# A change to a kernel

A Trainium2 kernel in raw Bass. Each change is traced through the code before it is run; then its result is given, and at the end why.

## The inputs

From the reference program:

~~~python
D_MODEL = 1024
BATCH = 1
SEQ = 512
DEPTH = 1
HEAD_DIM = 64
Q_BLOCK = 128
NSA_Q_HEADS = 8
NSA_KV_GROUPS = 2
NSA_HPG = NSA_Q_HEADS // NSA_KV_GROUPS
CMP_BLOCK = 32
CMP_STRIDE = 16
CMP_HIDDEN = 4 * HEAD_DIM
SLC_BLOCK = 64
N_SELECT = 16
N_LOCAL_FORCED = 2
WIN = 512
DIL_PATTERNS = ((128, 1), (512, 4), (2048, 16))
DIL_HPG = 4
DIL_HEADS = DIL_HPG * len(DIL_PATTERNS)
REL_BUCKETS = 32
REL_MAX_DIST = 2048
N_HEADS_TOTAL = NSA_Q_HEADS + DIL_HEADS
D_FF = 2816
EPS = 1e-6
NEG = -1e30
BIG = 1e30
NSA_Q_W = NSA_Q_HEADS * HEAD_DIM
NSA_KV_W = NSA_KV_GROUPS * HEAD_DIM
DIL_W = DIL_HEADS * HEAD_DIM
PROJ_WIDTHS = (NSA_Q_W, NSA_KV_W, NSA_KV_W, NSA_KV_W, NSA_KV_W, NSA_KV_W, NSA_KV_W,
               3 * NSA_Q_HEADS, DIL_W, DIL_W, DIL_W, D_MODEL, D_MODEL)
PROJ_WIDTH = sum(PROJ_WIDTHS)
BRANCH_A_W = NSA_Q_W
BRANCH_B_W = DIL_HPG * HEAD_DIM
kernel_name = "hybrid_nsa_dilated_macaron_block"
_drawn_inputs = setup_inputs
def setup_inputs(seed: int = 0) -> dict:
    key = jax.random.key(seed)
    ks = jax.random.split(key, 24)
    def w(k, shape, fan_in):
        return jax.random.normal(k, shape, jnp.float32) * fan_in ** -0.5
    def gain(k):
        return 1.0 + 0.05 * jax.random.normal(k, (DEPTH, D_MODEL), jnp.float32)
    L = DEPTH
    return {
        "x": jax.random.normal(ks[0], (BATCH, SEQ, D_MODEL), jnp.float32),
        "ffn1_norm_pre": gain(ks[1]),
        "ffn1_w_gu": w(ks[2], (L, D_MODEL, 2 * D_FF), D_MODEL),
        "ffn1_w_down": w(ks[3], (L, D_FF, D_MODEL), D_FF),
        "ffn1_norm_post": gain(ks[4]),
        "mix_norm_pre": gain(ks[5]),
        "w_in": w(ks[6], (L, D_MODEL, PROJ_WIDTH), D_MODEL),
        "cmp_pos_k": 0.1 * jax.random.normal(ks[7], (L, CMP_BLOCK, HEAD_DIM), jnp.float32),
        "cmp_w1_k": w(ks[8], (L, CMP_BLOCK * HEAD_DIM, CMP_HIDDEN), CMP_BLOCK * HEAD_DIM),
        "cmp_w2_k": w(ks[9], (L, CMP_HIDDEN, HEAD_DIM), CMP_HIDDEN),
        "cmp_pos_v": 0.1 * jax.random.normal(ks[10], (L, CMP_BLOCK, HEAD_DIM), jnp.float32),
        "cmp_w1_v": w(ks[11], (L, CMP_BLOCK * HEAD_DIM, CMP_HIDDEN), CMP_BLOCK * HEAD_DIM),
        "cmp_w2_v": w(ks[12], (L, CMP_HIDDEN, HEAD_DIM), CMP_HIDDEN),
        "w_branch_nsa": w(ks[13], (L, BRANCH_A_W, D_MODEL), BRANCH_A_W),
        "w_branch_dil": w(ks[14], (L, BRANCH_B_W, D_MODEL), BRANCH_B_W),
        "w_out": w(ks[15], (L, D_MODEL, D_MODEL), D_MODEL),
        "mix_norm_post": gain(ks[16]),
        "ffn2_norm_pre": gain(ks[17]),
        "ffn2_w_gu": w(ks[18], (L, D_MODEL, 2 * D_FF), D_MODEL),
        "ffn2_w_down": w(ks[19], (L, D_FF, D_MODEL), D_FF),
        "ffn2_norm_post": gain(ks[20]),
        "rel_bias": 0.1 * jax.random.normal(ks[21], (REL_BUCKETS, N_HEADS_TOTAL), jnp.float32),
    }
def setup_inputs(seed=0):
    import zlib
    import numpy as np
    out = dict(_drawn_inputs(seed))
    spreads = {}
    factors = {'cmp_pos_k': 5.941, 'ffn2_norm_post': 3.745}
    for name, (base, spread) in spreads.items():
        noise = np.random.default_rng([zlib.crc32(name.encode()), seed]).standard_normal(out[name].shape)
        drawn = base * np.exp(spread * noise) if base else spread * noise
        out[name] = __import__('jax').numpy.asarray(drawn.astype(out[name].dtype))
    for name, factor in factors.items():
        out[name] = (out[name] * factor).astype(out[name].dtype)
    return out
~~~

## The kernel

This version passes the check below. Parts that the changes do not touch are left out, as marked.

~~~python
import itertools
import math
import concourse.bass as bass
import numpy as np
from concourse import mybir
F32 = mybir.dt.float32
F32R = mybir.dt.float32r
ALU = mybir.AluOpType
ACT = mybir.ActivationFunctionType
AX_X = mybir.AxisListType.X
P = 128
S, D, F = 512, 1024, 2816
NT = S // P
KD = D // P
KF = F // P
HD = 64
# ... lines 17 to 25 left out
BIGGEST = 3e38
# ... lines 27 to 120 left out
def layer_kernel(nc, x, g1_pre, w1_gu, w1_down, g1_post, gm_pre, w_in, pos_k, cw1_k, cw2_k,
# ... lines 122 to 133 left out
    x_tok = at("x_tok", 0, [NT, D])
    xn_hi = at("xn_hi", 16 * K, [KD, S], F32R)
    xn_lo = at("xn_lo", 32 * K, [KD, S], F32R)
# ... lines 137 to 175 left out
    wg_raw = at("wg_raw", R + 68 * K, [KD, 24])
    wg = at("wg", R + 68 * K + 768, [KD, 48], F32R)
# ... lines 178 to 202 left out
    sig = at("sig", R + 16 * K, [2 * KD, S])
# ... lines 204 to 220 left out
    ident = small("ident", [P])
    stack = small("stack", [HD + 24])
    eps = small("eps", [1])
    gains = small("gains", [3, KD])
# ... lines 225 to 241 left out
    ps = nc.alloc_psum_tensor("ps", [P, 8, S], F32)
# ... lines 243 to 250 left out
    c_dram = nc.dram_tensor("dilated_weights", [S, 8], F32, kind="Internal").ap()
    sem = lambda name: nc.alloc_semaphore(name)
    raw_loaded = [sem("raw_loaded0"), sem("raw_loaded1")]
    hi_half, g1_loaded = sem("hi_half"), sem("g1_loaded")
    o_ready, w_half = sem("o_ready"), sem("w_half")
    g_scaled, up_scaled = sem("g_scaled"), sem("up_scaled")
    hi_ready, lo_ready, w_used = sem("hi_ready"), sem("lo_ready"), sem("w_used")
    x_loaded = [sem(f"x_loaded{q}") for q in range(4)]
    w0_loaded = [sem(f"w0_loaded{q}") for q in range(3)]
    w0_hi, w0_lo = sem("w0_hi"), sem("w0_lo")
    small_loaded, gains_loaded, x_sums = sem("small_loaded"), sem("gains_loaded"), sem("x_sums")
    consts, vec_filled, vec_stored = sem("consts"), sem("vec_filled"), sem("vec_stored")
    tab_negated, rows_stored = sem("tab_negated"), sem("rows_stored")
    xT_done = sem("xT_done")
    act_read, dve_read = sem("act_read"), sem("dve_read")
    h_ready, hhi_ready, hlo_ready = sem("h_ready"), sem("hhi_ready"), sem("hlo_ready")
    y_done, y_squared, y_sd_ready = sem("y_done"), sem("y_squared"), sem("y_sd_ready")
    y_rstd_ready, y_scaled, gain_loaded, y_half_ready = (
# ... lines 269 to 274 stand in the diff
    out_stored = sem("out_stored")
    biases_loaded, bias_n_loaded, cmp_loaded = sem("biases_loaded"), sem("bias_n_loaded"), sem("cmp_loaded")
    wg_loaded, wg_hi_ready, wg_lo_ready = sem("wg_loaded"), sem("wg_hi_ready"), sem("wg_lo_ready")
    gn_done, gates_ready = sem("gn_done"), sem("gates_ready")
    pairs_loaded, blk_ready, bhi_ready, blo_ready = [sem("pair_k_loaded"), sem("pair_v_loaded")], sem("blk_ready"), sem("bhi_ready"), sem("blo_ready")
    hid_ready, c2_done, kc_ready = sem("hid_ready"), sem("c2_done"), sem("kc_ready")
    stack_ready, gates_exp = sem("stack_ready"), sem("gates_exp")
    hidT_done, hidT_ready, g_row_ready, gT_done = sem("hidT_done"), sem("hidT_ready"), sem("g_row_ready"), sem("gT_done")
    s_done, s_biased, p_ready, pT_done, pT_ready, o_read = (
        sem("s_done"), sem("s_biased"), sem("p_ready"), sem("pT_done"), sem("pT_ready"), sem("o_read"))
    yc_ready = sem("yc_ready")
    branch_added = sem("branch_added")
    stats_stored, stats_loaded, e_in, e_ready, c_ready, c_stored, c_loaded = (
        sem("stats_stored"), sem("stats_loaded"), sem("e_in"), sem("e_ready"), sem("c_ready"), sem("c_stored"), sem("c_loaded"))
    w2_loaded = sem("w2_loaded")
    vdl_loaded = sem("vdl_loaded")
    v_stored, v_loaded = sem("v_stored"), sem("v_loaded")
    cT_gains = sem("gains_transposed")
# ... lines 293 to 313 left out
    xn = (xn_hi, xn_lo)
# ... lines 315 to 324 left out
    def weights_of(f, i, u, b):
# ... lines 326 to 330 left out
        if name[0] == "B":
            k0, c0 = (int(name[1]) - 1) * 4, (int(name[2]) - 1) * P
            return v[:, k0:k0 + 4, c0:c0 + P]
# ... lines 334 to 359 left out
    def paired_views(dst, c):
        out = []
        for h in range(2):
            to = dst[:, ring_slot(c), :].rearrange("p (k h g d) -> p k h g d", h=2, g=2, d=HD)[:, :, h]
            of = ring_raw[:, c % 2, :].rearrange("p (k g h d) -> p k g h d", h=2, g=2, d=HD)[:, :, :, h]
            out.append((to, of))
# ... lines 366 to 372 left out
    X_BANKS = ((2, 3, 4, 5, 6, 7, 2, 3), (0, 1, 4, 5, 6, 7, 0, 1), (2, 3, 4, 5, 6, 7, 2, 3))
    def xlo_event(r, m):
        return xlo_ready, KD * r + m + 1
    def b_event(m):
        return (b_done, m + 1) if m < KD - 1 else (w_used, BDIL + 1)
# ... lines 378 to 393 left out
    def wait_pT_free(engine, u):
        if 2 <= u < N0 + 2:
            engine.wait_ge(pv_done, u - 1)
        elif u >= N0 + 4:
            engine.wait_ge(pv_done, u - 3)
    block = nc.Block()
    with block:
        @block.sync
        def _(sp):
            def load_x(q):
                cols = slice(q * 256, q * 256 + 256)
                sp.dma_start(x_tok[:, :, cols], x[:, cols].rearrange("(t p) c -> p t c", p=P)).then_inc(x_loaded[q], 16)
            def load(i, c, first, second):
                if not (isinstance(i, int) and 2 * i + c < 2):
                    sp.wait_ge(lo_ready, 2 * i + (c - 1))
                for dst, src in (first, second):
# ... lines 410 to 421 left out
            def load_cols(n, w, c0):
                v = view(n, 256)
                src = by_k(w[:, c0:c0 + 256])
                load(0, n, (v[:, 0:4, :], src[:, 0:4, :]), (v[:, 4:8, :], src[:, 4:8, :]))
            def load_two(n, w, c0, c1):
                v = view(n, 256)
                load(0, n, (v[:, :, 0:P], by_k(w[:, c0:c0 + P])), (v[:, :, P:256], by_k(w[:, c1:c1 + P])))
# ... lines 429 to 481 left out
            for j in range(2 * NT):
                t, cols = j // 2, slice(j % 2 * S, j % 2 * S + S)
                sp.wait_ge(*((o_ready, j + 1) if t < NT - 1 else (o_last, j % 2 + 1)))
                sp.dma_start(out[t * P:t * P + P, cols], x_tok[:, t, cols]).then_inc(out_stored, 16)
            sp.wait_ge(out_stored, 16 * 2 * NT)
        @block.gpsimd
        def _(pool):
            pool.memset(ident[:, :], 0.0).then_inc(consts, 1)
# ... lines 490 to 492 left out
            pool.affine_select(out=ident[:, :], in_=ident[:, :], compare_op=ALU.not_equal, fill=1.0,
# ... lines 494 to 497 left out
            pool.tensor_tensor(stack[:, 0:HD], ident[:, 0:HD], ident[:, HD:P], ALU.add).then_inc(stack_ready, 1)
            pool.tensor_tensor(stack[0:48, HD:HD + 24], ident[0:48, 0:24], ident[0:48, 24:48], ALU.add).then_inc(stack_ready, 1)
# ... lines 500 to 505 left out
            def add_x(p):
                for j in range(2 * (NT - 1)):
                    t, cols = j // 2, slice(j % 2 * S, j % 2 * S + S)
                    pool.wait_ge(z_ready, 2 * (NT - 1) * p + j + 1)
                    pool.tensor_tensor(x_tok[:, t, cols], y_gained[:, t % 2, cols], x_tok[:, t, cols],
                                       ALU.add).then_inc(x_new if p < 2 else o_ready, 1)
# ... lines 512 to 517 left out
            pool.tensor_scalar(neg_tab[0:20, :], tab[0:20, :], -1.0, None, ALU.mult).then_inc(tab_negated, 1)
# ... lines 519 to 582 left out
            for g in range(3):
                for r in range(4):
                    c = e_n[:, 0, r, :] if g == 0 else c_p[:, r, g - 1, :]
                    pool.tensor_tensor(o_dil[:, g, r, :, :], o_dil[:, g, r, :, :],
                                       c.unsqueeze(2).broadcast_to([P, SLOTS, HD]), ALU.mult).then_inc(odil_scaled, 1)
# ... lines 588 to 597 left out
        def _(act):
            def hi(i, c, paired=False):
# ... lines 600 to 602 left out
                for dst, src in paired_views(ring_hi, c) if paired else [(ring_hi[:, ring_slot(c), :], ring_raw[:, c % 2, :])]:
                    e = act.activation(dst, src, ACT.Copy)
                e.then_inc(hi_ready, 1)
            def hi_half_of(n, h, paired=False):
                if paired:
                    dst, src = paired_views(ring_hi, n)[h]
                else:
                    half = slice(h * (W // 2), (h + 1) * (W // 2))
                    dst, src = ring_hi[:, ring_slot(n), half], ring_raw[:, n % 2, half]
                act.activation(dst, src, ACT.Copy).then_inc(hi_ready if h else hi_half, 1)
            def hi_halves(n, paired=False):
                act.wait_ge(raw_loaded[n % 2], 32 * (n // 2 + 1))
                act.wait_ge(w_used, n - 1)
                for h in range(2):
                    hi_half_of(n, h, paired)
            def root():
                act.activation(sd[:, :], x_ss[:, :], ACT.Sqrt, scale=1.0 / D, bias=eps[:, :]).then_inc(sd_ready, 1)
            def warm_root():
# ... lines 621 to 628 stand in the diff
                    if r == 0:
                        for q in range(4):
                            act.wait_ge(x_loaded[q], 16)
                    if t >= 2:
                        act.wait_ge(x_sums, NT * r + t - 1)
                    act.activation(squares[:, t % 2, :], x_tok[:, t, :], ACT.Square, accum_out=x_ss[:, t:t + 1]).then_inc(x_sums, 1)
                act.wait_ge(x_sums, NT * (r + 1))
            def take_y(p):
                spread = 1.0 if p == 1 else 4.0
                for j in range(2 * NT):
                    t = j // 2
                    act.wait_ge(*y_event(p, j))
                    if j >= 2:
                        act.wait_ge(y_squared, 2 * NT * p + j - 1)
                    act.activation(squares[:, 0, j % 2 * S:j % 2 * S + S], ps[:, j, :], ACT.Square,
                                   accum_out=y_ss[:, j:j + 1]).then_inc(y_squared, 1)
                    if j % 2:
                        act.wait_ge(y_squared, 2 * NT * p + j + 1)
                        act.wait_ge(y_half_ready, NT * p + t + 1)
                        act.activation(y_sd[:, t:t + 1], y_ss[:, j:j + 1], ACT.Sqrt, scale=spread / D,
                                       bias=y_half[:, t:t + 1]).then_inc(y_sd_ready, 1)
            def ffn(base, f, p):
# ... lines 651 to 654 left out
                def hi_mixed(b):
                    if b in (X11, X12):
                        act.wait_ge(x_normed, 4 * f + (3 if b == X11 else 4))
                    elif b != X22:
# ... lines 659 to 661 left out
                    act.activation(x_hi[b][:, :, :], x_source(b), ACT.Copy).then_inc(sx_hi, 1)
                def hi_block(i, u, b):
# ... lines 664 to 668 left out
                    act.activation(by_tile(block_at(0, f, b)), weights_of(f, i, u, b), ACT.Copy).then_inc(
# ... lines 670 to 674 left out
                def hi_h(n):
                    act.wait_ge(h_ready, UP * f + 2 * n + 2)
                    act.wait_ge(w_used, base + CLASSIC if n < 4 else first_down + n - 3)
                    act.activation(h_hi[:, n % 4, :], hT[:, 2 * n * S:2 * (n + 1) * S], ACT.Copy).then_inc(hhi_ready, 1)
                def seed(i, u):
# ... lines 680 to 683 left out
                    act.activation(y, x, ACT.Copy).then_inc(y_seeded, 1)
                def mixed(i, u, ahead=7, extra={}):
# ... lines 686 to 693 left out
                    act.activation(z_part[:, :], z, ACT.Copy).then_inc(z_taken, 1)
# ... lines 695 to 698 left out
                    act.activation(t_part[:, :], y, ACT.Copy).then_inc(t_taken, 1)
# ... lines 700 to 761 left out
            for i, g in enumerate((g1_pre, gm_pre, g2_pre)):
                act.dma_start(gains_row[i * KD:i * KD + KD, :], g.rearrange("(m p) -> m p", p=P)).then_inc(gains_loaded if i else g1_loaded, 16)
            for i, pos in enumerate((pos_k, pos_v)):
                act.dma_start(gains_row[3 * KD + 16 * i:3 * KD + 16 * i + 16, :],
# ... lines 766 to 768 left out
            def hi_first(q):
                act.wait_ge(w0_loaded[q] if q < 3 else raw_loaded[0], 32)
                quarter = slice(q * S, q * S + S)
                act.activation(ring_hi[:, ring_slot(0), quarter], ring_raw[:, 0, quarter], ACT.Copy).then_inc(w0_hi if q < 3 else hi_ready, 1)
# ... lines 773 to 780 left out
            for h in range(2):
                half = slice(h * (W // 2), (h + 1) * (W // 2))
                act.activation(ring_hi[:, ring_slot(1), half], ring_raw[:, 1, half], ACT.Copy).then_inc(hi_ready if h else w0_hi, 1)
# ... lines 784 to 786 left out
            for m in range(KD):
# ... lines 788 to 793 left out
            for i in range(NPROJ):
# ... lines 795 to 797 left out
                elif i:
                    hi(0, n + 2)
                if i == 1:
                    act.wait_ge(wg_loaded, 16)
                    act.activation(wg[:, :, 0:24], wg_raw[:, :, :], ACT.Copy).then_inc(wg_hi_ready, 1)
                if i in (6, 8):
                    act.wait_ge(blk_ready, 2 if i == 6 else 4)
                    act.activation((kb if i == 6 else vb)[:, :, 0:64], blk[:, :, :], ACT.Copy).then_inc(bhi_ready, 1)
            for step, (kind, i) in enumerate(MIX_ENDS):
                act.wait_ge(w_used, MIX + step + 1)
                if (kind, i) in (("c", 1), ("c", 3)):
                    act.activation(hid_row[:, i // 2, :, :].rearrange("p c j -> p (c j)"), ps[:, 4 + i // 2, 0:256],
                                   ACT.Copy).then_inc(hid_ready, 1)
# ... lines 811 to 815 left out
                if kind == "v" and i % 2:
                    for t in ((0, 1), (2, 3))[i // 2]:
                        e = act.activation(v_of(i, t), ps[:, V_BANK[i // 2][t], :], ACT.Copy, scale=rstd[:, t:t + 1])
# ... lines 819 to 830 left out
            def exps(u):
# ... lines 832 to 834 left out
                elif u >= N0 + 4:
# ... lines 836 to 838 left out
                if NDU <= u < N0:
                    act.activation(p_sb[:, u % 2, 0:256], s_sb[:, u % 2, 0:256], ACT.Exp, scale=-1.0).then_inc(p_ready, 1)
                    return
                c0 = 0
                for row in ALL[u]:
                    c1 = c0 + P * len(row[3])
                    least, den = stats_of(u)(row)
                    e = act.activation(p_of(u)[:, c0:c1], s_sb[:, u % 2, c0:c1], ACT.Exp, bias=least,
                                       scale=-1.0, accum_out=den)
                    c0 = c1
                e.then_inc(p_ready, 1)
            def take_second_pT(u):
                act.wait_ge(pT_done, u + 1)
                wait_pT_free(act, u)
                act.activation(pT_of(u), ps[:, 4 + u % 2, :], ACT.Copy).then_inc(pTb_ready, 1)
            def take_cmp_pT(u):
                act.wait_ge(pT_done, u + 1)
                wait_pT_free(act, u)
                act.activation(pT_of(u)[:, 0:256], ps[:, 4 + u % 2, 0:256], ACT.Copy).then_inc(pTc_ready, 1)
            def take_oT(j, b):
# ... lines 859 to 861 left out
                act.activation(oT_sb[:, b, :], ps[:, 6 + b, :], ACT.Copy).then_inc(oT_ready, 1)
            def take_o(u):
# ... lines 864 to 866 left out
                act.activation(o_dil[:, j // SLOTS, r0:r0 + rows, j % SLOTS, :],
                               heads2(ps[:, 6 + u % 2, 0:HD * rows]), ACT.Copy).then_inc(o_read, 1)
            for u in range(NU + 8):
# ... lines 870 to 879 left out
                if u == 1:
                    act.wait_ge(c2_done, 1)
                    for g in range(NSA_G):
                        rows = slice(g * HD, g * HD + HD)
                        act.activation(kc_pad[rows, g, :], ps[rows, 6, 256 + g * CPAD:256 + g * CPAD + CPAD], ACT.Copy)
                    for h in range(HPG):
                        rows = slice(h * CPAD, (h + 1) * CPAD)
                        e = act.activation(vc_diag[rows, :, h * HD:h * HD + HD], heads2(ps[rows, 6, 3 * P:4 * P]), ACT.Copy)
                    e.then_inc(kc_ready, 1)
                if u == 2:
                    act.wait_ge(gn_done, 1)
                    act.wait_ge(v_stored, 16)
                    act.activation(gates_row[0:48, :], ps[0:48, 7, :], ACT.Copy).then_inc(g_row_ready, 1)
                if u == 8:
                    act.wait_ge(gn_scaled, 1)
                    every = gates[:, :, :, :].rearrange("p t h b -> p (t h b)")
                    act.activation(every, every, ACT.Exp, scale=-1.0).then_inc(gates_exp, 1)
# ... lines 897 to 900 left out
                if u == N0 + 12:
                    act.wait_ge(e_in, 1)
                    act.activation(e_n[:, :, :, :], e_n[:, :, :, :], ACT.Exp, scale=-1.0).then_inc(e_ready, 1)
            hi(0, GATE + 2)
            for i in range(NGATE):
# ... lines 906 to 911 left out
                if i == 4:
                    for c in range(2):
                        act.wait_ge(yd_summed, 3 * (c + 1))
                        act.activation(yd_hi[:, c, :], yd[:, c, :], ACT.Copy).then_inc(ydhi_ready, 1)
                if i == 6:
                    for c in range(4):
                        act.wait_ge(ynT_done, c + 1)
                        act.activation(yn_hi[:, c, :], ps[:, 4 + c, :], ACT.Copy).then_inc(ynhi_ready, 1)
            hi(0, BDIL + 2)
            for i in range(2):
                for m in range(4 * i, 4 * i + 4):
                    act.wait_ge(merged, m + 1)
                    act.activation(xn_hi[:, m, :], mrg[:, m % 2, 1, :], ACT.Copy).then_inc(mhi_ready, 1)
# ... lines 925 to 930 left out
            for m in range(KD):
# ... lines 932 to 937 left out
        def _(dve):
# ... lines 939 to 943 left out
            def lo(i, c, paired=False):
# ... lines 945 to 948 left out
                    whole, rounded = paired_views(ring_lo, c), [dst for dst, _ in paired_views(ring_hi, c)]
                for (dst, src), r in zip(whole, rounded):
                    e = dve.tensor_tensor(dst, src, f32(r), ALU.subtract)
                e.then_inc(lo_ready, 1)
            def lo_half_of(n, h, count, paired=False):
                dve.wait_ge(*((hi_ready, n + 1) if h else (hi_half, count)))
                if paired:
                    (dst, src), r = paired_views(ring_lo, n)[h], paired_views(ring_hi, n)[h][0]
                else:
                    half = slice(h * (W // 2), (h + 1) * (W // 2))
                    dst, src, r = ring_lo[:, ring_slot(n), half], ring_raw[:, n % 2, half], ring_hi[:, ring_slot(n), half]
                return dve.tensor_tensor(dst, src, f32(r), ALU.subtract)
            def lo_halves(n, count, paired=False):
                lo_half_of(n, 0, count, paired).then_inc(w_half, 1)
                lo_half_of(n, 1, count, paired).then_inc(lo_ready, 1)
            def invert(i):
                dve.wait_ge(sd_ready, i + 1)
# ... lines 966 to 974 stand in the diff
                def half(t):
                    dve.wait_ge(y_squared, 2 * NT * p + 2 * t + 1)
                    dve.tensor_scalar(y_half[:, t:t + 1], y_ss[:, 2 * t:2 * t + 1], spread / D, least, ALU.mult,
                                      ALU.add).then_inc(y_half_ready, 1)
                def invert_y(t):
                    dve.wait_ge(y_sd_ready, NT * p + t + 1)
                    dve.reciprocal(y_rstd[:, t:t + 1], y_sd[:, t:t + 1]).then_inc(y_rstd_ready, 1)
                    dve.wait_ge(y_rstd_ready, NT * p + t + 1)
                def free(t):
                    if t >= 2:
                        dve.wait_ge(x_new if p < 2 else o_ready, (2 * (NT - 1) * p if p < 2 else 0) + 2 * (t - 1))
                for t in range(NT - 1):
                    half(t)
                    invert_y(t)
                    free(t)
                    for c in range(2):
                        cols = slice(c * S, c * S + S)
                        dve.scalar_tensor_tensor(out=y_gained[:, t % 2, cols], in0=ps[:, 2 * t + c, :], scalar=y_rstd[:, t:t + 1],
                                                 in1=gain_rows[:, cols], op0=ALU.mult, op1=ALU.mult).then_inc(z_ready, 1)
                t = NT - 1
                half(t)
                free(t)
                for c in range(2):
                    cols = slice(c * S, c * S + S)
                    dve.wait_ge(y_squared, 2 * NT * p + 2 * t + c + 1)
                    dve.tensor_tensor(y_gained[:, t % 2, cols], ps[:, 2 * t + c, :], gain_rows[:, cols], ALU.mult).then_inc(y_scaled, 1)
                invert_y(t)
                for c0, c1 in ((0, 256), (256, S), (S, D)) if p < 2 else ((0, S), (S, D)):
# ... lines 1003 to 1008 stand in the diff
                    slot = (base + n) % 2
                    dve.wait_ge(w_used, base + n + 1)
                    dve.tensor_tensor(silu_g[:, n % 2, :], ps[:, 2 * slot, :], rb[:, :], ALU.mult).then_inc(g_scaled, 1)
                    dve.tensor_tensor(h_f32[:, n % 2, :], ps[:, 2 * slot + 1, :], rb[:, :], ALU.mult).then_inc(up_scaled, 1)
                def gate(n):
                    dve.wait_ge(act_read, (0, PAIR_FFN2)[f] + n + 1)
                    dve.wait_ge(up_scaled, CLASSIC * f + n + 1)
                    dve.tensor_tensor(hT[:, n * S:n * S + S], silu_g[:, n % 2, :], h_f32[:, n % 2, :], ALU.mult).then_inc(h_ready, 1)
                def up(n):
                    scale(n)
                    gate(n)
                X_ALL = ((x_21[:, :, :], 0, 256), (x_22[:, :, :], 4, 256), (x_sum[X11][:, :, :], 0, 0), (x_sum[X12][:, :, :], 4, 0))
                def join_x(j):
                    dst, k0, t0 = X_ALL[j]
                    dve.wait_ge(*xlo_event(p, KD - 1))
                    dve.tensor_tensor(dst, f32(xn_hi[:, k0:k0 + 4, t0:t0 + 256]), f32(xn_lo[:, k0:k0 + 4, t0:t0 + 256]),
                                      ALU.add).then_inc(x_joined, 1)
                def norm_x(j):
                    ap, _, t0 = X_ALL[j]
                    dve.wait_ge(x_joined, 4 * f + j + 1)
                    dve.tensor_tensor(ap, ap, rb[:, t0:t0 + 256].unsqueeze(1).broadcast_to([P, 4, 256]),
                                      ALU.mult).then_inc(x_normed, 1)
                def mix_x(which):
                    dve.wait_ge(x_normed, 4 * f + 4)
                    x11, x12, s1, s2, s3 = [x_sum[b][:, :, :] for b in (X11, X12, S1, S2, S3)]
                    if which == 0:
                        dve.tensor_tensor(s1, x_21[:, :, :], x_22[:, :, :], ALU.add).then_inc(x_mixed, 1)
                        dve.tensor_tensor(s3, x11, x_21[:, :, :], ALU.subtract).then_inc(x_mixed, 1)
                    else:
                        dve.wait_ge(x_mixed, 4 * f + 2)
                        dve.tensor_tensor(s2, s1, x11, ALU.subtract).then_inc(x_mixed, 1)
                        dve.wait_ge(x_mixed, 4 * f + 3)
                        dve.tensor_tensor(x_21[:, :, :], x12, s2, ALU.subtract).then_inc(x_mixed, 1)
                def lo_mixed(b):
                    dve.wait_ge(sx_hi, 7 * f + X_ORDER.index(b) + 1)
                    dve.tensor_tensor(x_lo[b][:, :, :], x_source(b), f32(x_hi[b][:, :, :]), ALU.subtract).then_inc(sx_lo, 1)
                def lo_block(i, u, b):
# ... lines 1046 to 1049 left out
                    dve.tensor_tensor(by_tile(block_at(1, f, b)), weights_of(f, i, u, b), f32(by_tile(block_at(0, f, b))),
                                      ALU.subtract).then_inc(blk_lo[b] if b < 6 else lo_ready, 1)
                def mix_weights(i, u):
                    b11, b12, _, b22 = [ring_raw[:, u % 2, :].rearrange("p (k c) -> p k c", c=256)[:, k0:k0 + 4, c0:c0 + P]
                                        for k0 in (0, 4) for c0 in (0, P)]
# ... lines 1055 to 1059 left out
                    dve.tensor_tensor(t1, b12, b11, ALU.subtract).then_inc(t_ready[T1], 1)
                    dve.tensor_tensor(t3, b22, b12, ALU.subtract).then_inc(t_ready[T3], 1)
# ... lines 1062 to 1064 left out
                def mix_last(i, u):
                    b21 = ring_raw[:, u % 2, :].rearrange("p (k c) -> p k c", c=256)[:, 4:8, 0:P]
                    dve.wait_ge(t_ready[T2], of_step(f, i, u))
                    dve.tensor_tensor(weights_of(f, i, u, T4), b21, weights_of(f, i, u, T2), ALU.subtract).then_inc(t_ready[T4], 1)
                def lo_h(n):
                    dve.wait_ge(hhi_ready, DOWN * f + n + 1)
                    both = slice(2 * n * S, 2 * (n + 1) * S)
                    dve.tensor_tensor(hT_lo[:, both], hT[:, both], f32(h_hi[:, n % 4, :]), ALU.subtract).then_inc(hlo_ready, 1)
                def mixed(i, u, ahead=7, extra={}):
# ... lines 1074 to 1104 left out
                    dve.tensor_tensor(hT[:, at_j], silu_g[:, v, :], h_f32[:, v, :], ALU.mult).then_inc(h_ready, 1)
# ... lines 1106 to 1142 left out
                scale(CLASSIC - 1)
# ... lines 1144 to 1167 left out
            dve.tensor_copy(gains[:, 0, :], ps[:, 5, 0:KD]).then_inc(gains_ready, 1)
            dve.wait_ge(gains_ready, 1)
            def lo_first(q):
                dve.wait_ge(*((w0_hi, q + 1) if q < 3 else (hi_ready, 1)))
                quarter = slice(q * S, q * S + S)
                dve.tensor_tensor(ring_lo[:, ring_slot(0), quarter], ring_raw[:, 0, quarter], f32(ring_hi[:, ring_slot(0), quarter]),
                                  ALU.subtract).then_inc(w0_lo if q < 3 else lo_ready, 1)
            for q in range(4):
                lo_x(0, 2 * q)
                lo_first(q)
                lo_x(0, 2 * q + 1)
            for h in range(2):
                dve.wait_ge(*((hi_ready, 2) if h else (w0_hi, 4)))
                half = slice(h * (W // 2), (h + 1) * (W // 2))
                dve.tensor_tensor(ring_lo[:, ring_slot(1), half], ring_raw[:, 1, half], f32(ring_hi[:, ring_slot(1), half]),
                                  ALU.subtract).then_inc(lo_ready if h else w0_lo, 1)
            dve.wait_ge(cT_gains, 2)
            dve.tensor_copy(gains[:, 1:3, :].rearrange("p a b -> p (a b)"), ps[:, 6, KD:3 * KD])
            chain(dve.tensor_copy(posT[:, :, :].rearrange("p a b -> p (a b)"), ps[:, 6, 3 * KD:3 * KD + 32]))
# ... lines 1187 to 1193 stand in the diff
            lo(0, PROJ + 2)
            dve.wait_ge(*xlo_event(1, KD - 1))
            chain(dve.memset(vc_diag[:, :, :], 0.0))
            chain(dve.memset(kc_pad[:, :, :], 0.0))
            invert(1)
            chain(dve.tensor_copy(rb[:, :], ps[:, 7, :]))
            def take(dst, n, scale, strided):
                for c in range(2):
                    to, of, by = dst[:, c, :], ps[:, 2 * (n % 2) + c, :], rb[:, :]
                    if strided:
                        to = to.rearrange("p (r l) -> p l r", r=4)
                        of, by = of.rearrange("p (l r) -> p l r", r=4), by.rearrange("p (l r) -> p l r", r=4)
                    e = dve.scalar_tensor_tensor(out=to, in0=of, scalar=scale, in1=by, op0=ALU.mult, op1=ALU.mult)
                e.then_inc(dve_read, 1)
            def blocks(i, pair):
                dve.wait_ge(pairs_loaded[i], 64)
                if i == 0:
# ... lines 1211 to 1222 left out
            for i in range(NPROJ):
# ... lines 1224 to 1229 left out
                elif i < 4:
                    take(kv4[:, 2 * (i - 2):2 * (i - 2) + 2, :], n, 1.0, False)
                elif i < 7:
# ... lines 1233 to 1237 left out
                if i == 1:
                    dve.wait_ge(wg_hi_ready, 1)
                    dve.tensor_tensor(wg[:, :, 24:48], wg_raw[:, :, :], f32(wg[:, :, 0:24]), ALU.subtract).then_inc(wg_lo_ready, 1)
                if i in (5, 7):
                    blocks((i - 5) // 2, pair_k if i == 5 else pair_v)
                if i in (6, 8):
                    b = kb if i == 6 else vb
                    dve.wait_ge(bhi_ready, (i - 4) // 2)
                    dve.tensor_tensor(b[:, :, 64:P], blk[:, :, :], f32(b[:, :, 0:64]), ALU.subtract).then_inc(blo_ready, 1)
            for step, (kind, i) in enumerate(MIX_ENDS):
# ... lines 1248 to 1250 left out
                if kind == "v" and i % 2:
                    for t in ((2, 3), (0, 1))[i // 2]:
                        e = dve.tensor_scalar(v_of(i, t), ps[:, V_BANK[i // 2][t], :], rstd[:, t:t + 1], None, ALU.mult)
# ... lines 1254 to 1261 left out
            def add_bias(u):
# ... lines 1263 to 1265 left out
                if NDU <= u < N0:
# ... lines 1267 to 1269 left out
                    dve.tensor_tensor(s_sb[:, u % 2, 0:256].rearrange("p (g h n) -> p h g n", g=NSA_G, n=CPAD),
                                      sc.rearrange("p (h g n) -> p h g n", g=NSA_G, n=CPAD),
                                      nm_c[:, t % 2, :].rearrange("p (h g) -> p h g", g=NSA_G).unsqueeze(3)
                                      .broadcast_to([P, HPG, NSA_G, CPAD]), ALU.subtract).then_inc(s_biased, 1)
                    return
                c0 = 0
                for row in ALL[u]:
                    c1 = c0 + P * len(row[3])
                    least, _ = stats_of(u)(row)
                    e = dve.tensor_tensor_reduce(out=s_sb[:, u % 2, c0:c1], in0=ps[:, u % 4, c0:c1], in1=bias_of(row),
                                                 scale=1.0, scalar=BIGGEST, op0=ALU.add, op1=ALU.min, accum_out=least)
                    c0 = c1
                e.then_inc(s_biased, 1)
            def take_pT(u):
# ... lines 1284 to 1286 left out
                if u == 4:
                    dve.tensor_tensor(gates[:, :, :, :].rearrange("p t h b -> p t (h b)"),
                                      ps[:, 4 + u % 2, w:w + NT * 24].rearrange("p (t c) -> p t c", t=NT),
                                      rstd[:, :].unsqueeze(2).broadcast_to([P, NT, 24]), ALU.mult).then_inc(gn_scaled, 1)
# ... lines 1291 to 1298 left out
            def cmp_factors(t):
# ... lines 1300 to 1303 left out
                chain(dve.tensor_tensor(f_c[:, t, :], f_c[:, t, :], gates[:, t, :, 0], ALU.mult))
                if t == 0:
                    chain(dve.tensor_scalar(f_c[:, t, :], f_c[:, t, :], valid[:, :], None, ALU.mult))
            def cmp_out(t):
                dve.wait_ge(pv_done, NDU + t + 1)
                dve.tensor_tensor(y_nsa[:, t, :, :], heads2(ps[:, 6 + t % 2, :]), spread_head(f_c[:, t, :], HD),
                                  ALU.mult).then_inc(yc_ready, 1)
            def take_branch(j, b):
# ... lines 1312 to 1316 left out
                chain(dve.tensor_tensor(f2, f2, gates[:, :, j::HPG, 1 + b], ALU.mult))
                if j:
                    dve.wait_ge(branch_added, 2 * (j - 1) + b + 1)
                dve.tensor_tensor(heads2(o_tmp[:, b, :]), heads2(ps[:, 6 + b, :]),
                                  f.unsqueeze(2).broadcast_to([P, 8, HD]), ALU.mult).then_inc(o_nsa_read, 1)
            def dil_weights():
# ... lines 1323 to 1326 left out
                for g in range(3):
                    e = dve.tensor_tensor(e_n[:, g, :, :], st(g, 0), w_n[:, :, :], ALU.subtract)
                e.then_inc(e_in, 1)
            def dil_norm():
                st = lambda g, k: st_0[:, :, k, :] if g == 0 else st_n[:, :, 2 * (g - 1) + k, :]
                dve.wait_ge(e_ready, 1)
                chain(dve.tensor_tensor(w_n[:, :, :], e_n[:, 0, :, :], st(0, 1), ALU.mult))
                for g in (1, 2):
                    chain(dve.tensor_tensor(st(g, 1), e_n[:, g, :, :], st(g, 1), ALU.mult))
                    chain(dve.tensor_tensor(w_n[:, :, :], w_n[:, :, :], st(g, 1), ALU.add))
                chain(dve.reciprocal(w_n[:, :, :], w_n[:, :, :]))
                for g in (1, 2):
                    dve.tensor_tensor(c_n[:, :, g - 1, :], e_n[:, g, :, :], w_n[:, :, :], ALU.mult)
                dve.tensor_tensor(e_n[:, 0, :, :], e_n[:, 0, :, :], w_n[:, :, :], ALU.mult).then_inc(c_ready, 1)
# ... lines 1341 to 1360 left out
            def scale_gate(i):
                dve.wait_ge(w_used, GATE + i + 1)
                for c in range(2):
                    e = dve.tensor_tensor(sig[:, 2 * i + c, :], ps[:, 2 * (i % 2) + c, :], rb[:, :], ALU.mult)
# ... lines 1365 to 1386 left out
            for i in range(NGATE):
# ... lines 1388 to 1406 left out
                if i == 4:
                    for c in range(2):
                        dve.wait_ge(ydhi_ready, c + 1)
                        dve.tensor_tensor(yd_lo[:, c, :], yd[:, c, :], f32(yd_hi[:, c, :]), ALU.subtract).then_inc(ydlo_ready, 1)
                if i == 6:
                    for c in range(4):
                        dve.wait_ge(ynhi_ready, c + 1)
                        dve.tensor_tensor(yn_lo[:, c, :], ps[:, 4 + c, :], f32(yn_hi[:, c, :]), ALU.subtract).then_inc(ynlo_ready, 1)
            for m in range(KD):
# ... lines 1416 to 1418 left out
                dve.wait_ge(*b_event(m))
                dve.tensor_tensor(sig[:, KD + m, :], sig[:, KD + m, :], ps[:, 4 + m % 4, :], ALU.mult).then_inc(b_gated, 1)
            lo(0, BDIL + 2)
            for m in range(KD):
                dve.wait_ge(*a_event(m))
                if m == 0:
                    dve.wait_ge(b_gated, KD)
                dve.tensor_tensor(mrg[:, m % 2, 0, :], sig[:, m, :], ps[:, m % 4, :], ALU.mult).then_inc(a_gated, 1)
                dve.wait_ge(a_gated, m + 1)
                dve.tensor_tensor(mrg[:, m % 2, 1, :], mrg[:, m % 2, 0, :], sig[:, KD + m, :], ALU.add).then_inc(merged, 1)
                for done in ([m - 1] if m else []) + ([m] if m == KD - 1 else []):
                    dve.wait_ge(mhi_ready, done + 1)
                    dve.tensor_tensor(xn_lo[:, done, :], mrg[:, done % 2, 1, :], f32(xn_hi[:, done, :]),
                                      ALU.subtract).then_inc(mlo_ready, 1)
                if m % 4 == 3:
                    lo(0, BNSA + m // 4 + 2)
            lo(0, OUT + 2)
# ... lines 1436 to 1442 stand in the diff
            ffn(FFN2, 1, 2)
        @block.tensor
        def _(pe):
            def part(kind, slot, k0, width):
                return ring[kind][:, slot, k0:k0 + width]
            def cols_step(slot, norm=None, between={}, pair=None, quarters={}):
                for k in range(KD):
                    if k in between:
                        between[k]()
                    if norm is not None:
                        pe.wait_ge(*xlo_event(norm, k))
                    if k in quarters:
                        pe.wait_ge(*quarters[k])
                    for c in range(2):
                        for i, (a, b) in enumerate(MODES):
                            e = pe.matmul(ps[:, 2 * (slot if pair is None else pair) + c, :], part(a, slot, k * 256 + c * P, P), xn[b][:, k, :],
                                          start=(k == 0 and i == 0), stop=(k == KD - 1 and i == 2))
                e.then_inc(w_used, 1)
            def keep_warm(n, bank):
                for _ in range(n):
                    pe.matmul(ps[:, bank, 0:P], ident[:, :], ident[:, :], start=True, stop=True)
            def spread_rstd(i, bank):
                pe.wait_ge(rstd_ready, i + 1)
                for t in range(NT):
                    e = pe.matmul(ps[:, bank, t * P:t * P + P], rstd[:, t:t + 1].broadcast_to([P, P]), ident[:, :],
                                  start=True, stop=True)
                e.then_inc(rb_ready, 1)
            def transpose_gains():
                pe.wait_ge(gains_loaded, 64)
                pe.transpose(ps[:, 6, 0:56], gains_row[0:56, :], ident[0:56, 0:56]).then_inc(cT_gains, 1)
            def transpose_x(r, m, tiles=range(NT)):
                for t in tiles:
# ... lines 1475 to 1480 stand in the diff
                    if m == 3:
# ... lines 1482 to 1494 stand in the diff
                for m in range(2):
                    transpose_x(r, m, range(2))
                pe.wait_ge(z_ready, tiles01 + 2)
                for m in range(2, 4):
                    transpose_x(r, m, range(2))
                pe.wait_ge(x_new, tiles01 + 1)
                for m in range(4):
                    transpose_x(r, m, range(2, 3))
                pe.wait_ge(y_scaled, 2 * r)
# ... lines 1504 to 1512 stand in the diff
                        pe.wait_ge(lo_ready, base + n + 1)
                    if n >= 2:
                        pe.wait_ge(up_scaled, CLASSIC * f + n - 1)
                    norm, between, quarters = None, {}, {}
                    if n == 0:
                        norm = p
                        between = transpose_rest(p) if p else {1: lambda: first_x(4), 2: lambda: first_x(5),
                                                               3: lambda: first_x(6), 4: lambda: first_x(7), 6: transpose_gains}
                        quarters = {} if p else {0: (w0_lo, 1), 2: (w0_lo, 2), 4: (w0_lo, 3), 6: (lo_ready, 1)}
                    elif n == 1:
                        between = {6: lambda: spread_rstd(p, 7)} if p else {4: lambda: spread_rstd(0, 7)}
                        quarters = {} if p else {0: (w0_lo, 4), 4: (lo_ready, 2)}
                    cols_step(ring_slot(base + n), norm, between, (base + n) % 2, quarters)
                def product(i, u, b, last=False):
                    starting = isinstance(i, int) and 2 * i + u == 0
                    starts = isinstance(i, int) and 2 * i + u < 2
                    x, y, z = CORNERS[u % 2]
# ... lines 1530 to 1601 left out
            pe.transpose(ps[:, 5, 0:KD], gains_row[0:KD, :], ident[0:KD, 0:KD]).then_inc(cT_gains, 1)
# ... lines 1603 to 1684 left out
            def operands(row):
# ... lines 1686 to 1692 left out
                else:
# ... lines 1694 to 1697 left out
                    c0 = (kind == "w") * P + g * HD
                    v = [v_all[:, x, c0 - before:c0 + HD + after] for x in keys]
                return q, k, v
            def scores(u):
                if u >= 4:
                    pe.wait_ge(s_biased, u - 2)
                if NDU <= u < N0:
                    for t in (u - NDU, u - NDU + 1):
# ... lines 1706 to 1708 left out
                        for g in range(NSA_G):
                            pe.matmul(by_group[:, g], bias_cT[:, g, tokens], ident[:, :], start=(g == 0), stop=False,
# ... lines 1711 to 1716 left out
                c0 = 0
                for i in range(len(ALL[u])):
                    c1 = c0 + P * len(ALL[u][i][3])
                    for half in range(2):
                        q, k, _ = operands(ALL[u + half][i])
                        e = pe.matmul(ps[:, (u + half) % 4, c0:c1], q, k, start=True, stop=True)
                        if i == len(ALL[u]) - 1:
                            e.then_inc(s_done, 1)
                    c0 = c1
            def transposes(u):
# ... lines 1727 to 1730 left out
                for x in range(n):
                    e = pe.transpose(ps[:, 4 + u % 2, x * P:x * P + P], p_of(u)[:, x * P:x * P + P], ident[:, :])
# ... lines 1733 to 1790 left out
            def turn_back(j, b):
                pe.wait_ge(oT_ready, 2 * j + b + 1)
                for t in range(NT):
                    e = pe.transpose(ps[:, 6 + b, t * P:t * P + P], oT_sb[:, b, t * P:t * P + P], ident[:, :])
# ... lines 1795 to 1804 left out
            def small_gates(ks):
                for k in ks:
                    pe.matmul(ps[0:48, 7, :], wg[:, k, :], xn_hi[:, k, :], start=(k == 0), stop=False, skip_group_check=True)
                    e = pe.matmul(ps[0:24, 7, :], wg[:, k, 0:24], xn_lo[:, k, :], start=False, stop=(k == KD - 1),
                                  skip_group_check=True)
                if KD - 1 in ks:
# ... lines 1811 to 1820 left out
            small_gates(range(3, KD))
# ... lines 1822 to 1855 left out
            for c in range(2):
                for g in range(3):
# ... lines 1858 to 1861 left out
                    for r in range(4):
                        e = pe.transpose(ps[:, 4 + (3 * c + g) % 4, r * P:r * P + P],
                                         o_dil[:, g, r, 2 * c:2 * c + 2, :].rearrange("p a b -> p (a b)"), ident[:, :])
# ... lines 1865 to 1869 left out
            for c in range(4):
                for t in range(NT):
                    e = pe.transpose(ps[:, 4 + c, t * P:t * P + P],
                                     y_nsa[:, t, 2 * c:2 * c + 2, :].rearrange("p a b -> p (a b)"), ident[:, :])
# ... lines 1874 to 1880 left out
            for m in range(KD):
# ... lines 1882 to 1887 left out
                e.then_inc(b_done if m < KD - 1 else w_used, 1)
            pe.wait_ge(act_read, PAIR_FFN2)
            for m in range(KD):
# ... lines 1891 to 1900 left out
            pe.wait_ge(b_gated, KD)
            for i in range(4):
# ... lines 1903 to 1905 left out
                for t in (2, 3, 0, 1) if i == 0 else range(NT):
                    if i == 0 and t == 0:
                        pe.wait_ge(a_gated, KD)
                    for c in range(2):
                        for kk in range(2):
                            k = 2 * i + kk
                            for q, (a, b) in enumerate(MODES):
                                e = pe.matmul(ps[:, 2 * t + c, :], xn[b][:, k, t * P:t * P + P], part(a, ring_slot(n), kk * D + c * S, S),
                                              start=(k == 0 and q == 0), stop=(k == KD - 1 and q == 2), skip_group_check=True)
# ... lines 1915 to 1938 left out
~~~

## The check

Each version is built for the chip and then run in the instruction-level simulator with its race detector on. The run must end, and the outputs must be finite and agree with the reference within bounds. A version can fail by a data race, a semaphore race, a deadlock, NaN or inf, wrong values, a read of memory that it has not written, or a refusal by the build. The simulator fills memory that was never written with NaN and refuses most reads of bytes that still belong to an earlier tile. The race detector takes semaphore waits and drains, with what follows from them, as order. Queue order serves between TensorE's matmuls and transposes, except in the row-tile case below; on another engine it does not order a compute instruction's write after an earlier compute instruction's read, whatever the distance. It also counts as data races, when nothing orders them, two engines on one PSUM bank and 32-partition quadrant, reads included; two matmuls from different row tiles of one tiling mode into one bank and quadrant; and two Pool instructions in which different Q7 cores both read or both write the same 16 partitions, the cores being counted from each operand's start partition. A wait on an engine's compute instruction covers its earlier compute instructions. Most reads of SBUF or PSUM bytes last written under another tensor's name are refused, padding included.

## Change 1, to the kernel above

~~~diff
--- before.py
+++ after.py
@@ -269,6 +269,7 @@
         sem("y_rstd_ready"), sem("y_scaled"), sem("gain_loaded"), sem("y_half_ready"))
     sd_ready, rstd_ready, rb_ready = sem("sd_ready"), sem("rstd_ready"), sem("rb_ready")
     x_new, x_last = sem("x_new"), sem("x_last")
+    xT_part, x0_hi = sem("xT_part"), sem("x0_hi")
     o_last, z_ready = sem("o_last"), sem("z_ready")
     xhi_ready, xlo_ready, gates_scaled, gn_scaled = (
         sem("xhi_ready"), sem("xlo_ready"), sem("gates_scaled"), sem("gn_scaled"))
@@ -621,8 +622,14 @@
                 act.wait_ge(consts, 5)
                 act.activation(warm[:, :], eps[:, :], ACT.Sqrt, scale=1.0 / D, bias=eps[:, :])
             def hi_x(r, m):
+                c0 = 0
+                if r and m == 0:
+                    c0 = (NT - 1) * P
+                    act.wait_ge(xT_part, r)
+                    act.activation(xn_hi[:, m, 0:c0], ps[:, X_BANKS[r][m], 0:c0], ACT.Copy,
+                                   scale=gains[:, r, m:m + 1]).then_inc(x0_hi, 1)
                 act.wait_ge(xT_done, KD * r + m + 1)
-                act.activation(xn_hi[:, m, :], ps[:, X_BANKS[r][m], :], ACT.Copy,
+                act.activation(xn_hi[:, m, c0:S], ps[:, X_BANKS[r][m], c0:S], ACT.Copy,
                                scale=gains[:, r, m:m + 1]).then_inc(xhi_ready, 1)
             def square_x(r):
                 for t in range(NT):
@@ -966,9 +973,15 @@
                 dve.reciprocal(rstd[:, :], sd[:, :]).then_inc(rstd_ready, 1)
                 dve.wait_ge(rb_ready, i + 1)
             def lo_x(r, m):
+                c0 = 0
+                if r and m == 0:
+                    c0 = (NT - 1) * P
+                    dve.wait_ge(x0_hi, r)
+                    dve.scalar_tensor_tensor(out=xn_lo[:, m, 0:c0], in0=ps[:, X_BANKS[r][m], 0:c0], scalar=gains[:, r, m:m + 1],
+                                             in1=f32(xn_hi[:, m, 0:c0]), op0=ALU.mult, op1=ALU.subtract)
                 dve.wait_ge(xhi_ready, KD * r + m + 1)
-                dve.scalar_tensor_tensor(out=xn_lo[:, m, :], in0=ps[:, X_BANKS[r][m], :], scalar=gains[:, r, m:m + 1],
-                                         in1=f32(xn_hi[:, m, :]), op0=ALU.mult, op1=ALU.subtract).then_inc(xlo_ready, 1)
+                dve.scalar_tensor_tensor(out=xn_lo[:, m, c0:S], in0=ps[:, X_BANKS[r][m], c0:S], scalar=gains[:, r, m:m + 1],
+                                         in1=f32(xn_hi[:, m, c0:S]), op0=ALU.mult, op1=ALU.subtract).then_inc(xlo_ready, 1)
             def add_y(p):
                 dve.wait_ge(gain_loaded, 16 * (p + 1))
                 spread, least = (1.0, EPS) if p == 1 else (4.0, 4 * EPS)
@@ -1003,6 +1016,8 @@
                     dve.wait_ge(y_scaled, 2 * p + c0 // S + 1)
                     dve.scalar_tensor_tensor(out=x_tok[:, t, c0:c1], in0=y_gained[:, t % 2, c0:c1], scalar=y_rstd[:, t:t + 1],
                                              in1=x_tok[:, t, c0:c1], op0=ALU.mult, op1=ALU.add).then_inc(x_last if p < 2 else o_last, 1)
+                    if p < 2 and c0 < S:
+                        lo_x(p + 1, c0 // 256)
             def ffn(base, f, p):
                 first_down = base + UP
                 def scale(n):
@@ -1187,7 +1202,7 @@
             dve.wait_ge(sd_ready, 1)
             dve.reciprocal(rstd[:, :], sd[:, :]).then_inc(rstd_ready, 1)
             ffn(FFN1, 0, 0)
-            for m in range(KD):
+            for m in range(2, KD):
                 lo_x(1, m)
                 if m == 3:
                     lo(0, PROJ + 1, paired=True)
@@ -1436,7 +1451,7 @@
             lo(0, OUT + 3)
             lo_halves(FFN2, 3 + 2 * NV)
             add_y(1)
-            for m in range(KD):
+            for m in range(2, KD):
                 lo_x(2, m)
                 if m == 3:
                     lo(0, FFN2 + 1)
@@ -1475,6 +1490,8 @@
                     e = pe.transpose(ps[:, X_BANKS[r][m], t * P:t * P + P], x_tok[:, t, m * P:m * P + P], ident[:, :])
                 if NT - 1 in tiles:
                     e.then_inc(xT_done, 1)
+                elif m == 0 and NT - 2 in tiles:
+                    e.then_inc(xT_part, 1)
             def first_x(*ms):
                 for m in ms:
                     pe.wait_ge(x_loaded[m // 2], 16)
@@ -1482,13 +1499,13 @@
                         pe.wait_ge(gains_ready, 1)
                     transpose_x(0, m)
             def transpose_rest(r):
-                def second(m):
+                def last_tile(*ms):
                     def of():
-                        pe.wait_ge(x_new, 2 * (NT - 1) * r)
-                        pe.wait_ge(x_last, 3 * r)
-                        transpose_x(r, m, range(2 if m < 6 else 0, NT))
+                        pe.wait_ge(x_last, 3 * (r - 1) + 1 + min(ms[0] // 2, 2))
+                        for m in ms:
+                            transpose_x(r, m, range(NT - 1, NT))
                     return of
-                return {1: second(4), 2: second(5), 4: second(6), 5: second(7)}
+                return {1: last_tile(2, 3), 2: last_tile(4, 5), 4: lambda: transpose_x(r, 6), 5: lambda: transpose_x(r, 7)}
             def renew_x(r):
                 tiles01 = 2 * (NT - 1) * (r - 1) + 4
                 pe.wait_ge(x_new, tiles01)
@@ -1504,9 +1521,12 @@
                 pe.wait_ge(y_squared, 2 * NT * r)
                 for m in range(4, 6):
                     transpose_x(r, m, range(2))
-                for m in range(4):
-                    pe.wait_ge(x_last, 3 * (r - 1) + 1 + m // 2)
-                    transpose_x(r, m, range(3, NT))
+                pe.wait_ge(x_last, 3 * (r - 1) + 1)
+                for m in range(2):
+                    transpose_x(r, m, range(NT - 1, NT))
+                pe.wait_ge(x_new, tiles01 + 2)
+                for m in range(4, 6):
+                    transpose_x(r, m, range(2, NT - 1))
             def ffn(base, f, p):
                 def up(n):
                     if p or n > 1:
~~~

### Trace

1. The hunks in order:
 - Two semaphores, `xT_part` and `x0_hi`, are added.
 - ACT `hi_x(r, m)`: for `r` nonzero and `m == 0`, columns 0:384 of `ps[:, X_BANKS[r][0]]` are copied to `xn_hi` after `xT_part`, and columns 384:512 after `xT_done`.
 - DVE `lo_x(r, m)`: the same split, the first part after `x0_hi`, writing `xn_lo`.
 - DVE `add_y(p)`: after the x chunks 0:256 and 256:512 it calls `lo_x(p + 1, 0)` and `lo_x(p + 1, 1)`.
 - The two loops over `lo_x` now start at 2.
 - PE `transpose_x`: increments `xT_part` when `m == 0` and tile 2 ends the range.
 - PE `transpose_rest`: last tiles of m=2..5, then full m=6 and m=7.
 - PE `renew_x`: tile 3 only for m=0,1; tile 2 for m=4,5.

2. Counts of `xT_part`. In `renew_x(1)` the calls for m=0 use `range(2)` (neither 3 nor 2 inside, no increment), `range(2, 3)` (3 absent, 2 present, +1) and `range(3, 4)` (increments `xT_done`). For r=0 the full range contains 3, so only `xT_done` moves. `xT_part` is therefore 1 in r=1 and 2 in r=2, matching `act.wait_ge(xT_part, r)`. `x0_hi` rises once per round, matching `dve.wait_ge(x0_hi, r)`. Only one engine increments each, so no semaphore race appears.

3. Does calling `lo_x` inside `add_y` close a cycle? For p=0, DVE issues the chunk 0:256 and brings `x_last` to 1, then waits `x0_hi` 1. ACT needs `xT_part` 1, which PE gives after tile 2 of m=0, needing only `x_new` 5. DVE next waits `xhi_ready` 9; ACT needs `xT_done` 9; PE needs `x_last` 1 and the preceding `y_scaled` 2, both already issued. For chunk 256:512, `x_last` becomes 2 and `lo_x(1, 1)` waits `xhi_ready` 10, which comes from the m=1 tile 3 transpose, behind the same `x_last` 1. Columns 128:256 are in chunk 0, so the data is there. For p=1 the bases are `x_last` 4, `xhi_ready` 17 and 18. No cycle on printed lines.

4. The moved last tiles. `last_tile(2, 3)` waits `3 * (r - 1) + 1 + min(1, 2)` = 2 for r=1; m=2,3 use columns 256:512, finished by chunk two. `last_tile(4, 5)` waits for 3, and columns 512:768 are in chunk three. m=6,7 follow in PE order after that wait, and `x_new` reached `tiles01 + 2` = 6 in `renew_x`, so all tiles hold new x. `between[1]` runs before the k=1 wait, and k=2 needs m=2 after that; `between[2]` precedes k=4. `lo_x` for m=2 runs after `add_y` has issued chunk three, so no wait points backwards.

5. Reuse of bank for m=6. `X_BANKS[1][6]` is 0, also the bank of m=0. `between[4]` comes after `xlo_event` for k=0..3, so DVE has finished `lo_x(1, 0)`, which itself followed ACT. The xlo increment covers the earlier partial DVE instruction as well. For r=2, m=6 is bank 2 and again m=0's. That reuse is ordered.

6. Now the partial reads against the tile 3 transpose. For r=1 the bank is `X_BANKS[1][0]` = 0; for r=2 it is 2. ACT's new read is `ps[:, X_BANKS[r][m], 0:c0]`, after `xT_part`. PE then goes on with `y_scaled`, `y_squared`, m=4,5 tiles 0 and 1, and `pe.wait_ge(x_last, 3 * (r - 1) + 1)`, then writes `ps[:, 0, 384:512]` over all 128 partitions. Does any of these waits cover ACT's partial read?
 - `y_squared` 8 is met by ACT's squares in `take_y(0)`. The later `y_sd_ready` comes from `take_y` too. The read depends on `take_y` in no printed way that would put it before these increments; if it is after `take_y` in ACT's queue, these counts cannot cover it.
 - `x_last` 1 is incremented by DVE after `y_scaled` and `invert_y`; DVE waits `x0_hi` only after issuing that instruction.
 So PE never learns of `x0_hi` before its write. The columns differ, but the bank and all four quadrants are the same, and the PSUM page of the Trainium skill says that a TensorE write and a ScalarE or VectorE read on one bank and quadrant collide even at disjoint columns.

7. DVE's partial read is worse placed. It is queued directly after the instruction that increments `x_last` to 1, and that increment is exactly what releases PE's tile 3 write into bank 0. DVE's read waits `x0_hi`, PE's write waits `x_last` 1, and neither waits on the other. A wait on `x_last` covers DVE instructions before the incrementing one, not the following `scalar_tensor_tensor`. PE's write and DVE's read of bank 0, quadrants 0 to 3, are unordered regardless of what ACT's hidden calls look like.

8. A third pair: ACT's second read, `ps[:, 0, 384:512]`, waits `xT_done` 9, whose chain goes back to PE and `x_last` 1. DVE's read of 0:384 is in neither chain. Two engines reading one bank and quadrant count also. The SBUF side is clean: `xn_hi[:, 0, 0:384]` is read after `x0_hi`, and the second ACT write touches other columns.

9. Old form for comparison: one ACT read after `xT_done` and one DVE read after `xhi_ready` were sequenced PE, ACT, DVE per bank. The split gives up that sequence for m=0.

10. Weighing: semaphore counts, data dependences and the progress of all queues hold. The values would come out right in a run that does not model collisions. The pair in step 7 is unordered on every schedule, first in round r=1, before any output. A PSUM bank race between PE's tile 3 transpose and DVE's (also ACT's) partial read is forecast.

Verdict before the run: it fails with a data race (chance of passing: 4 in 100).

### Result

The version failed with a data race.

~~~text
PsumBankConflict: PSUM bank conflict (core 0): PE WRITE(ps) and the earlier DVE READ(ps) both use PSUM bank 0, partitions 0-31, and nothing orders them: the earlier instruction is DVE instruction #327 and engine PE is only synchronized with DVE instructions through #326.
Prior Instruction I-2638 : DVE TensorScalarPtr wait:S[x0_hi]>=1 out=[dt.float32r@xn_lo_51_set:[[4096, 128], [1, 384]]] in=[dt.float32@ps_set:[[4096, 128], [1, 384]], dt.float32@gains_150_set+8:[[24, 128], [1, 1]], dt.float32@xn_hi_50_set:[[4096, 128], [1, 384]]] op0=AluOpType.mult reverse0=False op1=AluOpType.subtract reverse1=False apply_transpose=False is_tensor_scalar_addr=False is_scalar_tensor_tensor=True is_tensor_tensor_scan=False negate_second_output=False 
Current Instruction I-5443 :  PE Matmult wait:S[x_last]>=1 out=[dt.float32@ps_set+384:[[4096, 128], [1, 128]]] in=[dt.float32@ident_147_set:[[128, 128], [1, 128]], dt.float32@x_tok_49_set+3072:[[4096, 128], [1, 128]]] start_tensor_calc=True stop_tensor_calc=True is_transpose=True tile_size=(128, 128) tile_position=(0, 0)  update:S[xT_done]++1
~~~

## Trying a fix

Step 7 found this: DVE instruction #327 is the 0:384 read of bank 0 after `x0_hi` 1; PE's tile 3 write at `ps` +384 waits `x_last` 1, reaching only #326. PE must wait for that read, which also orders steps 6 and 8's pairs, both rounds.

~~~diff
--- before.py
+++ after.py
@@ -270,5 +270,5 @@
     sd_ready, rstd_ready, rb_ready = sem("sd_ready"), sem("rstd_ready"), sem("rb_ready")
     x_new, x_last = sem("x_new"), sem("x_last")
-    xT_part, x0_hi = sem("xT_part"), sem("x0_hi")
+    xT_part, x0_hi, x0_lo = sem("xT_part"), sem("x0_hi"), sem("x0_lo")
     o_last, z_ready = sem("o_last"), sem("z_ready")
     xhi_ready, xlo_ready, gates_scaled, gn_scaled = (
@@ -979,5 +979,5 @@
                     dve.wait_ge(x0_hi, r)
                     dve.scalar_tensor_tensor(out=xn_lo[:, m, 0:c0], in0=ps[:, X_BANKS[r][m], 0:c0], scalar=gains[:, r, m:m + 1],
-                                             in1=f32(xn_hi[:, m, 0:c0]), op0=ALU.mult, op1=ALU.subtract)
+                                             in1=f32(xn_hi[:, m, 0:c0]), op0=ALU.mult, op1=ALU.subtract).then_inc(x0_lo, 1)
                 dve.wait_ge(xhi_ready, KD * r + m + 1)
                 dve.scalar_tensor_tensor(out=xn_lo[:, m, c0:S], in0=ps[:, X_BANKS[r][m], c0:S], scalar=gains[:, r, m:m + 1],
@@ -1523,4 +1523,5 @@
                     transpose_x(r, m, range(2))
                 pe.wait_ge(x_last, 3 * (r - 1) + 1)
+                pe.wait_ge(x0_lo, r)
                 for m in range(2):
                     transpose_x(r, m, range(NT - 1, NT))
~~~

`x0_lo` reaches `r` only after DVE's partial read, itself behind ACT's through `x0_hi`. PE then writes tile 3, and `xT_done` releases ACT's second read. No cycle shows: the partial reads need only tiles 0 to 2, and the message shows DVE's read done before that write in round 1. Round 2 has the same printed order. One semaphore is added. The remaining risk is a fault behind left-out ACT or DVE lines. Chance of passing: 87 in 100.

The patched version passed the check.

The run confirms that ordering PE's tile 3 write after DVE's partial read suffices in both rounds; it tested the three hunks only together, and the patched version was not run on a chip. The patch cures the fault. It gives up the overlap of the partial reads with the last tile's transposes: m=1's tile 3 and tile 2 of m=4 and 5, in other banks, also queue behind `x0_lo`.

## Why change 1 failed

The rule, in the check and on the Trainium skill's PSUM page, goes by bank and 32-partition quadrant, so disjoint columns do not help. Before the change ACT read m=0 only after `xT_done`, hence after tile 3, and DVE only after `xhi_ready`.

A chip would be harmed whenever the two overlap: by the PSUM page, a TensorE write against a VectorE read raises `PSUM_COLLISION`, status 1004, and the colliding reader mostly gets wrong data. Change 1 was not run on a chip.

The trace in hindsight. The forecast of failure was right, and step 7 decided it. Step 3 is false where it says PE gives `xT_part` 1 "needing only `x_new` 5"; PE's queue has also passed `z_ready` 6 before that. DVE supplies it without the new `lo_x`, so there is still no cycle. ACT's `take_y` position in step 6 rested on left-out lines; the pair in step 7 did not need it. The result reports only the DVE pair. The pairs of steps 6 and 8 are likely real too; the patched version orders both, so its pass does not test them apart.

To carry over. When a consumer's read of a PSUM tile is split so that part of it runs before the producer's last write, check that this write waits for the early reads or goes to another bank or 32-partition quadrant; disjoint columns, and a wait on the reader engine's preceding instruction, do not order the pair.
